# A change to a kernel

A Trainium2 kernel in raw Bass. Each change is traced through the code before it is run; then its result is given, and at the end why.

## The inputs

From the reference program:

~~~python
D_MODEL = 1024
BATCH = 1
SEQ = 1024
DEPTH = 1
GRID_W = 64
CTX_LEN = 256
EPS = 1e-6
POS_BASE = 10000.0
ML_WIDTH = D_MODEL // 2
N_ML_HEADS = 4
ML_HEAD_DIM = ML_WIDTH // N_ML_HEADS
ML_CHUNK = 64
CONV_W = 3
N_ML_GATES = 4 * N_ML_HEADS
GLA_V_WIDTH = D_MODEL - ML_WIDTH
GLA_K_WIDTH = GLA_V_WIDTH // 2
N_GLA_HEADS = 4
GLA_KEY_DIM = GLA_K_WIDTH // N_GLA_HEADS
GLA_VAL_DIM = GLA_V_WIDTH // N_GLA_HEADS
GLA_RANK = 16
GLA_GATE_TAU = 16.0
GLA_CHUNK = 16
N_EXPERTS = 16
EC_FACTOR = 2
D_EXPERT = D_MODEL
OFF_ML_Q = 0
OFF_ML_K = OFF_ML_Q + ML_WIDTH
OFF_ML_V = OFF_ML_K + ML_WIDTH
OFF_ML_O = OFF_ML_V + ML_WIDTH
OFF_ML_G = OFF_ML_O + ML_WIDTH
OFF_GLA_Q = OFF_ML_G + N_ML_GATES
OFF_GLA_K = OFF_GLA_Q + GLA_K_WIDTH
OFF_GLA_V = OFF_GLA_K + GLA_K_WIDTH
OFF_GLA_R = OFF_GLA_V + GLA_V_WIDTH
OFF_GLA_A = OFF_GLA_R + GLA_V_WIDTH
PROJ_WIDTH = OFF_GLA_A + 2 * GLA_RANK
kernel_name = "hybrid_mlstm_gla_ec_moe_prefix_dit"
_drawn_inputs = setup_inputs
def setup_inputs(seed: int = 0) -> dict:
    key = jax.random.key(seed)
    ks = jax.random.split(key, 24)
    D, E, F = D_MODEL, N_EXPERTS, D_EXPERT
    def nrm(k, shape, scale):
        return scale * jax.random.normal(k, shape, jnp.float32)
    gate_base = jnp.repeat(jnp.array([0.0, 3.0, 0.0, 3.0], jnp.float32), N_ML_HEADS)
    return {
        "x": nrm(ks[0], (BATCH, SEQ, D), 1.0),
        "c": nrm(ks[1], (BATCH, D), 1.0),
        "ctx": nrm(ks[2], (BATCH, CTX_LEN, D), 1.0),
        "c_ctx": nrm(ks[3], (D,), 1.0),
        "w_ada": nrm(ks[4], (DEPTH, D, 6 * D), 0.5 * D ** -0.5),
        "b_ada": nrm(ks[5], (DEPTH, 6 * D), 0.02),
        "g_mix_pre": 1.0 + nrm(ks[6], (DEPTH, D), 0.05),
        "g_mix_post": 1.0 + nrm(ks[7], (DEPTH, D), 0.05),
        "g_ffn_pre": 1.0 + nrm(ks[8], (DEPTH, D), 0.05),
        "g_ffn_post": 1.0 + nrm(ks[9], (DEPTH, D), 0.05),
        "w_in": nrm(ks[10], (DEPTH, D, PROJ_WIDTH), D ** -0.5),
        "conv_qk": nrm(ks[11], (DEPTH, CONV_W, 2 * ML_WIDTH), 0.5),
        "b_ml_gates": gate_base + nrm(ks[12], (DEPTH, N_ML_GATES), 0.1),
        "w_gla_a2": nrm(ks[13], (DEPTH, 2, GLA_RANK, GLA_K_WIDTH), GLA_RANK ** -0.5),
        "b_gla_a": nrm(ks[14], (DEPTH, 2, GLA_K_WIDTH), 0.1),
        "g_ml_norm": 1.0 + nrm(ks[15], (DEPTH, ML_WIDTH), 0.05),
        "g_gla_norm": 1.0 + nrm(ks[16], (DEPTH, GLA_V_WIDTH), 0.05),
        "w_out": nrm(ks[17], (DEPTH, D, D), D ** -0.5),
        "w_router": nrm(ks[18], (DEPTH, D, E), D ** -0.5),
        "w_e_gate": nrm(ks[19], (DEPTH, E, D, F), D ** -0.5),
        "w_e_up": nrm(ks[20], (DEPTH, E, D, F), D ** -0.5),
        "w_e_down": nrm(ks[21], (DEPTH, E, F, D), F ** -0.5),
    }
def setup_inputs(seed=0):
    import zlib
    import numpy as np
    out = dict(_drawn_inputs(seed))
    spreads = {}
    factors = {'g_ffn_post': 4.588, 'g_ml_norm': 3.217}
    for name, (base, spread) in spreads.items():
        noise = np.random.default_rng([zlib.crc32(name.encode()), seed]).standard_normal(out[name].shape)
        drawn = base * np.exp(spread * noise) if base else spread * noise
        out[name] = __import__('jax').numpy.asarray(drawn.astype(out[name].dtype))
    for name, factor in factors.items():
        out[name] = (out[name] * factor).astype(out[name].dtype)
    return out
~~~

## The kernel

This version passes the check below. Parts that the changes do not touch are left out, as marked.

~~~python
from contextlib import ExitStack
import numpy as np
import concourse.bass as bass
from concourse import mybir
F32 = mybir.dt.float32
F32R = mybir.dt.float32r
U32 = mybir.dt.uint32
ALU = mybir.AluOpType
ACT = mybir.ActivationFunctionType
AX = mybir.AxisListType
ds = bass.ds
P = 128
D = 1024
SEQ = 1024
CTX = 256
ALL = CTX + SEQ
EPS = 1e-6
GRID_W = 64
POS_BASE = 10000.0
ML_W = 512
NH = 4
HD = 128
GK_W = 256
GV_W = 512
RANK = 16
TAU = 16.0
N_EXP = 16
CAP = 2 * SEQ // N_EXP
F = D
KC = D // P
TC = CTX // P
TL = SEQ // P
TA = TC + TL
UW = 256
OFF_Q, OFF_K, OFF_V, OFF_O, OFF_G = 0, 512, 1024, 1536, 2048
OFF_GQ = OFF_G + 4 * NH
OFF_GK = OFF_GQ + GK_W
OFF_GV = OFF_GK + GK_W
OFF_R = OFF_GV + GV_W
OFF_A = OFF_R + GV_W
# ... lines 41 to 47 left out
NSMALL = _n
COLS = dict(_cols)
ADA_FIRST = list(range(8))
ADA_REST = list(range(8, 24))
IN_UNITS = ["G", "k0", "k1", "q0", "q1", "v0", "v1", "gk", "gq", "gv0", "gv1", "o0", "o1", "r0", "r1"]
STREAM = [("ada", j) for j in ADA_FIRST]
# ... lines 54 to 61 left out
AT = {("in", n): STREAM.index(("in", IN_UNITS.index(n))) for n in IN_UNITS}
AT |= {("ada", j): STREAM.index(("ada", j)) for j in range(24)}
AT |= {("out", j): STREAM.index(("out", j)) for j in range(4)}
PAIRS = {}
# ... lines 66 to 68 left out
TOK_BANKS = 6
BASE = 16512
KB = 1024
AT_SMALL, AT_HT, AT_RING, AT_OUT = BASE, BASE + 13 * KB, BASE + 93 * KB, BASE + 141 * KB
BANK = 512
EV_C0 = 15
ML_T0 = 4
GLA_SCALE = float(GK_W // NH) ** -0.5
LN_HD = 0.5 * float(np.log(HD))
EU = 12
EH = 4
def build(nc, I, out):
    ctx = ExitStack()
    with ctx:
        def at(name, offset, shape, dt=F32):
            return nc.alloc_sbuf_tensor_at(name, shape, dt, offset=offset)
        def sem(name):
            return ctx.enter_context(nc.semaphore(name))
        xn2_dram = nc.dram_tensor("xn2_dram", [SEQ, D], F32).ap()
        acc_dram = nc.dram_tensor("acc_dram", [SEQ, D], F32).ap()
        psum = ctx.enter_context(nc.psum_tensor("psum", [P, 8 * BANK], F32))
        off = [AT_SMALL]
        def small(name, shape, dt=F32):
            t = at(name, off[0], shape, dt)
            off[0] += (int(np.prod(shape[1:])) * 4 + 31) // 32 * 32
            assert off[0] <= AT_HT, off[0] - AT_SMALL
            return t
# ... lines 96 to 99 left out
        modc = small("modc", [P, 6 * KC, 2])
        amix = small("amix", [P, 2, KC])
        cst = small("cst", [P, 3, TA, 2 * NH])
        ssq = small("ssq", [P, 16])
        rstd = small("rstd", [P, 16])
# ... lines 105 to 113 left out
        def col(name):
            a, b = COLS[name]
            return sm[:, a:b]
        h_hi = at("h_hi", AT_HT, [P, KC, ALL], F32R)
        h_lo = at("h_lo", AT_HT + 40 * KB, [P, KC, ALL], F32R)
        raw = [at(f"raw{s}", AT_RING + 8 * KB * s, [P, KC, UW]) for s in range(2)]
        w_hi = [at(f"w_hi{s}", AT_RING + 16 * KB + 8 * KB * s, [P, KC, UW], F32R) for s in range(2)]
        w_lo = [at(f"w_lo{s}", AT_RING + 32 * KB + 8 * KB * s, [P, KC, UW], F32R) for s in range(2)]
        xs = at("xs", AT_OUT, [P, TA, D])
        pos_l = at("pos_l", AT_OUT + 40 * KB, [P, TL, D // 2])
        h32 = at("h32", AT_OUT + 40 * KB, [P, 2, ALL])
        c_st = at("c_st", AT_OUT + 58 * KB, [P, KC, P], F32R)
        c32 = at("c32", AT_OUT + 62 * KB, [P, 2, KC, 2])
        mod_rows = at("mod_rows", AT_OUT + 63 * KB, [P, 2, UW])
        pos_c = at("pos_c", AT_OUT + 56 * KB, [P, D // 2])
        kT = at("kT", AT_OUT, [P, NH, ALL])
        qT = at("qT", AT_OUT + 20 * KB, [P, NH, SEQ])
        rows_na = at("rows_na", AT_OUT + 36 * KB, [P, 2, ALL])
# ... lines 132 to 136 left out
        def ml(name, n):
            return [at(f"{name}{d}", AT_RING + 2 * KB * (2 * n + d), [P, NH, P]) for d in range(2)]
# ... lines 139 to 152 left out
        def stage(j):
            return ht_f[:, KC + j, CTX + 512:ALL]
# ... lines 155 to 160 left out
        def og(t):
            return ht_f[:, KC + t, CTX:CTX + GV_W]
        def gla_bank(d, j, n):
            return psum[:, BANK * (4 * d + j):BANK * (4 * d + j) + n]
# ... lines 165 to 167 left out
        def two_banks(b):
            v = psum[:, b * BANK:(b + 2) * BANK].rearrange("p (b n) -> p b n", b=2)
            return v[:, :, 0:2 * (HD + 1)].rearrange("p b (j e) -> p b j e", j=2)
        kv_ps, num_ps = two_banks(4), two_banks(6)
        modps = psum[:, 7 * BANK:7 * BANK + 12 * KC].rearrange("p (j r) -> p j r", r=2)
        s_small, s_x, s_pos = sem("s_small"), sem("s_x"), sem("s_pos")
        raw_full = [sem("raw_full0"), sem("raw_full1")]
        hi_ready, lo_ready = sem("hi_ready"), sem("lo_ready")
        konst, ones_set = sem("konst"), sem("ones_set")
# ... lines 177 to 179 left out
        ada_rows, ada_evac, ada_cols = sem("ada_rows"), sem("ada_evac"), sem("ada_cols")
        mod1_ready = sem("mod1_ready")
        ssq_done, std_done, xn_ready = sem("ssq_done"), sem("std_done"), sem("xn_ready")
        xt_ready, h32_ready, h_ready, hhi_ready = sem("xt_ready"), sem("h32_ready"), sem("h_ready"), sem("hhi_ready")
# ... lines 184 to 187 left out
        def wait_used(eng, n):
            kind, j = STREAM[n]
            if kind == "ada" and n < 8:
                eng.wait_ge(ada_rows, n + 1)
            elif n <= AT["in", "q1"]:
                eng.wait_ge(tile_mm, 2 * (n - 8) + 2)
            elif kind == "ada":
                eng.wait_ge(ada_rows, j + 1)
            elif kind == "in" and IN_UNITS[j] in ("gk", "gq"):
                eng.wait_ge(tile_mm, 12 if IN_UNITS[j] == "gk" else 14)
            else:
                name = IN_UNITS[j] if kind == "in" else f"out{j}"
                eng.wait_ge(tok_mm, PAIRS[name][0] + PAIRS[name][1])
        def pair_out(eng, p):
            if p < PAIRS["o0"][0]:
                eng.wait_ge(tok_dve if p % 2 else tok_act, p // 2 + 1 if p % 2 == 0 else (p + 1) // 2)
            elif p < PAIRS["r0"][0]:
                eng.wait_ge(tok_dve, 10 + p - PAIRS["o0"][0] + 1)
            elif p < PAIRS["out0"][0]:
                eng.wait_ge(tok_act, 10 + p - PAIRS["r0"][0] + 1)
            else:
                q = p - PAIRS["out0"][0]
                eng.wait_ge(tok_dve if q % 2 else tok_act, 18 + q // 2 + 1)
        def tok_ps(p, r):
            return psum[:, BANK * (p % TOK_BANKS) + UW * r:BANK * (p % TOK_BANKS) + UW * (r + 1)]
        def tokv(p, r):
            return tok_ps(p, r).rearrange("p (h n) -> p h n", n=HD)
# ... lines 215 to 218 left out
        def at_least(eng, s, v):
            if not isinstance(v, int) or v > 0:
                eng.wait_ge(s, v)
        def scan_steps(eng, front, back):
            def args(t):
                i, d = t // 2, t % 2
                if t < ML_T0:
                    return t, None, d, (i if d == 0 else TC - 1 - i)
                return t, t - ML_T0, d, (i if d == 0 else TC + TA - 1 - i)
# ... lines 228 to 242 left out
        def chunk_cols(c):
            return ds(P * c, P)
# ... lines 245 to 304 left out
        def e_ps(b):
            return psum[:, b * BANK:(b + 2) * BANK]
        def quarter(b, q):
            o = BANK * (b + q % 2) + UW * (q // 2)
            return psum[:, o:o + UW]
        block = ctx.enter_context(nc.Block())
        def t_lat(s):
            return psum[:, 2048 * s:2048 * s + SEQ]
        def t_ctx(s):
            return psum[:, 2048 * s + SEQ:2048 * s + ALL]
        def unit_src(kind, j):
            if kind == "ada":
                return I["w_ada"].rearrange("(k p) n -> p k n", p=P)[:, :, UW * j:UW * (j + 1)]
            return I["w_in_units" if kind == "in" else "w_out_units"][j].rearrange("p (k n) -> p k n", k=KC)
        @block.sync
        def _(sp):
            sp.dma_start(sm[:], I["small"]).then_inc(s_small, 16)
            sp.dma_start(xs[:, 0:TC, :], I["ctx"].rearrange("(t p) d -> p t d", p=P)).then_inc(s_x, 16)
            sp.dma_start(xs[:, TC:TA, :], I["x"].rearrange("(t p) d -> p t d", p=P)).then_inc(s_x, 16)
            for half in range(2):
                sp.dma_start(pos_c[64 * half:64 * half + 64, :], I["pos_col"]).then_inc(s_pos, 16)
                sp.dma_start(pos_l[64 * half:64 * half + 64, :, :],
                             I["pos_row"].rearrange("(t h) n -> h t n", h=2)[half].partition_broadcast(64)).then_inc(s_pos, 16)
            def load_unit(n):
                if n >= 2:
                    sp.wait_ge(hi_ready, n - 1)
                    sp.wait_ge(lo_ready, n - 1)
                sp.dma_start(raw[n % 2][:], unit_src(*STREAM[n])).then_inc(raw_full[n % 2], 16)
            for n in range(EV_C0):
                load_unit(n)
            sp.wait_ge(ml_norm, 4)
            for n in range(EV_C0, AT["out", 0]):
# ... lines 337 to 340 left out
            for half in range(2):
                sp.dma_start(pos_c2[64 * half:64 * half + 64, :], I["pos_col"]).then_inc(s_pr, 16)
            sp.wait_ge(yt_mm, KC)
            sp.dma_start(x_res[:], I["x"].rearrange("(t p) d -> p t d", p=P)).then_inc(s_xr, 16)
            sp.wait_ge(hi_ready, len(STREAM))
            sp.wait_ge(lo_ready, len(STREAM))
            for half in range(2):
                sp.dma_start(pos_r2[64 * half:64 * half + 64, :, :],
                             I["pos_row"].rearrange("(t h) n -> h t n", h=2)[half].partition_broadcast(64)).then_inc(s_pr, 16)
            def expert_src(e, u):
                if 4 <= u < 8:
                    c = slice(UW * (u - 4), UW * (u - 3))
                    return I["w_e_up"][ds(e, 1), :, c].rearrange("o (k p) n -> p (o k) n", p=P)
                w = I["w_e_gate"] if u < 4 else I["w_e_down"]
                r = 2 * P * (u % 4)
                return w[ds(e, 1), r:r + 2 * P, :].rearrange("o (k p) n -> p (o k) n", p=P)
            def load_expert_unit(e, u):
                dst = e_raw[u][:].rearrange("p (k n) -> p k n", k=KC if 4 <= u < 8 else 2)
                sp.dma_start(dst, expert_src(e, u)).then_inc(e_full[u], 16)
# ... lines 360 to 366 left out
            sp.wait_ge(zeros_set, 1)
            sp.dma_start(acc_dram.rearrange("(t p) d -> p t d", p=P), zeros[:].unsqueeze(1).to_broadcast([P, TL, D])).then_inc(acc_zeroed, 16)
            sp.wait_ge(lg_mm, TL)
            for u in range(6, EU):
# ... lines 371 to 385 left out
        def _(pool):
            pool.memset(ident[:], 0.0).then_inc(konst, 1)
            pool.memset(mask_add[:], 0.0).then_inc(konst, 1)
            pool.memset(sel_s[:], 0.0).then_inc(konst, 1)
            pool.memset(one_s[:], 0.0).then_inc(konst, 1)
            pool.wait_ge(konst, 4)
            pool.affine_select(out=ident[:], in_=ident[:], compare_op=ALU.not_equal, fill=1.0, base=0,
                               pattern=[[-1, P]], channel_multiplier=1).then_inc(konst, 1)
            pool.affine_select(out=mask_add[:, 0, :], in_=mask_add[:, 0, :], compare_op=ALU.is_ge, fill=-1e30,
                               base=0, pattern=[[1, P]], channel_multiplier=-1).then_inc(konst, 1)
            pool.affine_select(out=mask_add[:, 1, :], in_=mask_add[:, 1, :], compare_op=ALU.is_ge, fill=-1e30,
                               base=0, pattern=[[-1, P]], channel_multiplier=1).then_inc(konst, 1)
            for d in range(2):
                v = sel_s[:, NH * d:NH * d + NH]
                pool.affine_select(out=v, in_=v, compare_op=ALU.not_equal, fill=1.0, base=-32 * d,
                                   pattern=[[-1, NH]], channel_multiplier=1).then_inc(konst, 1)
            v = one_s[:, :]
            pool.affine_select(out=v, in_=v, compare_op=ALU.not_equal, fill=1.0, base=0,
                               pattern=[[-1, 2]], channel_multiplier=1).then_inc(konst, 1)
            pool.wait_ge(konst, 10)
            pool.affine_select(out=v, in_=v, compare_op=ALU.not_equal, fill=1.0, base=-2,
                               pattern=[[-1, 2]], channel_multiplier=1).then_inc(konst, 1)
            pool.wait_ge(stat_ready, 1)
            pool.wait_ge(tok_mm, 10)
            pool.wait_ge(konst, 11)
            pool.memset(ml_c[:], 0.0).then_inc(ml_zero, 1)
            pool.memset(h_ml[:], 0.0).then_inc(ml_zero, 1)
            pool.memset(sel_r[:], 0.0).then_inc(ml_zero, 1)
            pool.wait_ge(ml_zero, 3)
            for d in range(2):
                v = sel_r[:, NH * d:NH * d + NH, :]
                pool.affine_select(out=v, in_=v, compare_op=ALU.not_equal, fill=1.0, base=-32 * d,
                                   pattern=[[-1, NH], [0, P]], channel_multiplier=1).then_inc(ml_zero, 1)
            pool.wait_ge(conv_act, 8)
            def stage_k(t, l, d, c):
                at_least(pool, kt_mm, t - 1)
                pool.tensor_copy(ml_ks[d][:], kT[:, :, chunk_cols(c)]).then_inc(kst_ready, 1)
# ... lines 423 to 425 left out
            pool.memset(ht_f[:, KC:2 * KC, CTX:CTX + GV_W], 0.0)
            pool.memset(ht_f[:, KC:KC + 2, CTX + 512:ALL], 0.0).then_inc(zero_g, 1)
            pool.wait_ge(s_xr, 16)
            pool.wait_ge(s_pr, 64)
            pool.tensor_tensor(x_res[:, :, 0:D // 2], x_res[:, :, 0:D // 2], pos_r2[:], ALU.add).then_inc(pos_added, 1)
            pool.tensor_tensor(x_res[:, :, D // 2:D], x_res[:, :, D // 2:D],
                               pos_c2[:].unsqueeze(1).to_broadcast([P, TL, D // 2]), ALU.add).then_inc(pos_added, 1)
            pool.wait_ge(x1_ready, TL)
            pool.memset(zeros[:], 0.0).then_inc(zeros_set, 1)
            def gather(e, copied, n):
                pool.tensor_copy(tok_g[:], tokens[:, ds(e, 1)]).then_inc(copied, 1)
                pool.wait_ge(h2_stored, 16 * TL)
                pool.wait_ge(copied, n)
                pool.indirect_dma_start(x_tok[:], None, xn2_dram, bass.IndirectOffsetOnAxis(ap=tok_g[:, 0:1], axis=0)).then_inc(gathered, 16)
            def scatter(e):
                pool.wait_ge(y_free, e + 2)
                pool.tensor_copy(tok_s[:], tokens[:, ds(e, 1)]).then_inc(tok_s_ok, 1)
                pool.wait_ge(acc_zeroed, 16)
                pool.wait_ge(tok_s_ok, e + 1)
                pool.indirect_dma_start(acc_dram, bass.IndirectOffsetOnAxis(ap=tok_s[:, 0:1], axis=0), y_exp[:], None,
                                        compute_op=ALU.add).then_inc(scattered, 16)
                pool.wait_ge(scattered, 16 * e + 16)
                pool.nop().then_inc(y_taken, 1)
# ... lines 449 to 457 left out
        def _(act):
            n_act = [0]
            def act_link(ins):
                n_act[0] += 1
                ins.then_inc(act_seq, 1)
                act.wait_ge(act_seq, n_act[0])
            def split_hi(n):
                act.wait_ge(raw_full[n % 2], 16 * (n // 2 + 1))
                if n >= 2:
                    wait_used(act, n - 2)
                act.activation(w_hi[n % 2][:], raw[n % 2][:], ACT.Copy).then_inc(hi_ready, 1)
            act.wait_ge(s_small, 16)
            cc = col("c").rearrange("p (k r) -> p k r", k=KC)
            act.activation(c32[:, 0, :, :], cc, ACT.Silu).then_inc(c_silu, 1)
            act.wait_ge(s_x, 32)
            act.wait_ge(xn_ready, 1)
            for t in range(TA):
                if t >= 2:
                    act.wait_ge(ssq_done, t - 1)
                act.activation(psum[:, 2048 + D * (t % 2):2048 + D * (t % 2 + 1)], xs[:, t, :], ACT.Square,
                               accum_out=ssq[:, t:t + 1]).then_inc(ssq_done, 1)
            act.wait_ge(ssq_done, TA + 1)
            act.activation(rstd[:, 0:TA], ssq[:, 0:TA], ACT.Sqrt).then_inc(std_done, 1)
            def ada_evac_rows(n):
                act.wait_ge(ada_rows, n + 1)
                if n >= 2:
                    act.wait_ge(ada_cols, n - 1)
                act.activation(mod_rows[:, n % 2, :], psum[:, BANK * (n % 2):BANK * (n % 2) + UW], ACT.Copy).then_inc(ada_evac, 1)
            for n in range(8):
                split_hi(n)
                if n:
                    ada_evac_rows(n - 1)
            ada_evac_rows(7)
            split_hi(8)
            act.wait_ge(mod1_ready, 1)
            for k in range(KC):
                act.wait_ge(xt_ready, k + 1)
                if k >= 2:
                    act.wait_ge(h_ready, k - 1)
                s = k % 2
                act.activation(h32[:, s, 0:CTX], t_ctx(s), ACT.Identity, bias=modc[:, k, 1:2],
                               scale=amix[:, 1, k:k + 1])
                act.activation(h32[:, s, CTX:ALL], t_lat(s), ACT.Identity, bias=modc[:, k, 0:1],
                               scale=amix[:, 0, k:k + 1]).then_inc(h32_ready, 1)
                act.wait_ge(h32_ready, k + 1)
                act.activation(h_hi[:, k, :], h32[:, s, :], ACT.Copy).then_inc(hhi_ready, 1)
            def conv_first(i, part, h, has_ctx):
                dst, j = (kT, NH + h) if part else (qT, h)
                act.wait_ge(tile_mm, i + 1)
                w = col("conv")[:, 2 * NH + j:2 * NH + j + 1]
                s = i % 2
                if part:
                    act.activation(dst[:, h, 0:CTX], t_ctx(s), ACT.Copy, scale=w)
                    act.activation(dst[:, h, CTX:ALL], t_lat(s), ACT.Copy, scale=w).then_inc(conv_mid, 1)
                else:
                    act.activation(dst[:, h, :], t_lat(s), ACT.Copy, scale=w).then_inc(conv_mid, 1)
            def conv_silu(i, part, h):
                act.wait_ge(conv_free, i - 1)
                v = (kT if part else qT)[:, h, :]
                act.activation(v, v, ACT.Silu).then_inc(conv_act, 1)
            split_hi(9)
            for t in range(2):
                act.wait_ge(tile_mm, t + 1)
                dst = gate_rows if t == 0 else row_f
                act.activation(dst[:, 0:CTX], t_ctx(t), ACT.Identity, bias=col("b_gates")[:, t:t + 1])
                act.activation(dst[:, CTX:ALL], t_lat(t), ACT.Identity, bias=col("b_gates")[:, t:t + 1]).then_inc(g_free, 1)
            split_hi(10)
            act.wait_ge(g_free, 2)
            act_link(act.activation(row_a[:], row_f[:], ACT.Abs))
            act_link(act.activation(row_a[:], row_a[:], ACT.Exp, scale=-1.0))
            act.activation(row_a[:], row_a[:], ACT.Ln, bias=1.0).then_inc(row_act, 1)
            conv_first(2, 1, 0, True)
            conv_first(3, 1, 1, True)
            act.wait_ge(row_dve, 1)
            act.activation(rows_na[:, 1, :], rows_na[:, 1, :], ACT.Exp).then_inc(row_act, 1)
            act.activation(row_f[:], row_f[:], ACT.Exp).then_inc(row_act, 1)
            act.activation(row_m[:], row_m[:], ACT.Exp, scale=-1.0, bias=ln_hd[:, 0:1]).then_inc(row_act, 1)
            split_hi(11)
            conv_silu(2, 1, 0)
# ... lines 537 to 561 left out
            def ml_front(t, l, d, c):
                act.wait_ge(kt_mm, t + 1)
                at_least(act, kv_mm, t - 1)
                for h in range(NH):
                    i = act.activation(ml_kh[d][:, h, :], kt_ps[:, h, :], ACT.Copy,
                                       scale=cst[:, 1, ds(c, 1), NH * d + h])
                i.then_inc(kh_ready, 1)
                if l is not None:
                    act.wait_ge(d_ready, l + 1)
                    act.activation(ml_w[d][:], ml_w[d][:], ACT.Exp).then_inc(w_ready, 1)
# ... lines 572 to 578 left out
            def small_ada(n):
                kind, j = STREAM[n]
                if kind == "ada":
                    act.wait_ge(ada_rows, j + 1)
                    act.wait_ge(ada_cols, j - 1)
                    act.activation(mod_rows[:, j % 2, :], psum[:, 6 * BANK:6 * BANK + UW], ACT.Copy).then_inc(ada_evac, 1)
# ... lines 585 to 641 left out
            def b_of(dp, l, c):
                return b_ctx[:, dp, chunk_cols(c)] if l is None else ht_f[:, dp, chunk_cols(c)]
# ... lines 644 to 660 left out
            def gla_back(t, l, d, c):
                act.wait_ge(gkv_mm, t + 1)
                for i in range(2):
                    v = gla_bank(d, 2, 4 * HD)[:, 2 * HD * i:2 * HD * (i + 1)]
                    x = act.activation(v, v, ACT.Copy, scale=gcol[:, 4, 2 * d + i, ds(c, 1)])
                x.then_inc(kvs_ready, 1)
# ... lines 667 to 678 left out
            def y_pair(u, q):
                p = PAIRS["out0"][0] + 4 * u + q
                src = psum[:, BANK * (p % TOK_BANKS):BANK * (p % TOK_BANKS + 1)].rearrange("p (r n) -> p r n", r=2)
                return p, src, y_out[:, 2 * q:2 * q + 2, UW * u:UW * (u + 1)]
# ... lines 683 to 713 left out
            def e_split_hi(e, u):
                act.wait_ge(e_full[u], 16 * e + 16)
                act.wait_ge(w_used, EU * e + u + 1)
                act.activation(e_hi[u % EH][:], e_raw[u][:], ACT.Copy).then_inc(e_hi_ok, 1)
            def xt_hi_part(e):
                act.wait_ge(xt_mm, e + 1)
                act.activation(xt_hi[:].rearrange("p k n -> p (k n)"), e_ps(6), ACT.Copy).then_inc(xt_hi_ok, 1)
            def hd_hi_part(e, q):
                act.wait_ge(hd_mm, 4 * e + q + 1)
                act.activation(hd_hi[:, 2 * q:2 * q + 2, :], quarter(0, q).rearrange("p (k n) -> p k n", k=2), ACT.Copy).then_inc(hd_hi_ok, 1)
            def e_split_his(e, units):
                for u in units:
                    e_split_hi(e, u)
            def expert_act(e, last):
# ... lines 728 to 742 left out
                act.wait_ge(y_taken, e + 1)
                act.activation(y_exp[:], e_ps(4), ACT.Copy, scale=gates[:, ds(e, 1)]).then_inc(y_free, 1)
                if not last:
                    e_split_his(e + 1, range(3, 7))
# ... lines 747 to 755 left out
            for j in range(4):
                act.wait_ge(acc_full[j], 16)
                for t in (2 * j, 2 * j + 1):
                    at_least(act, a_ssq, 4 * (j - 1) + 4)
                    act.activation(e_ps(4 + 2 * (t % 2)), acc[:, t, :], ACT.Square, accum_out=ssq[:, t:t + 1]).then_inc(a_ssq, 1)
                act.wait_ge(a_ssq, 4 * j + 3)
                act.activation(rstd[:, 2 * j:2 * j + 2], ssq[:, 2 * j:2 * j + 2], ACT.Sqrt).then_inc(a_ssq, 1)
        @block.vector
        def _(dve):
            n_dve = [0]
            def link(ins):
                n_dve[0] += 1
                ins.then_inc(dve_seq, 1)
                dve.wait_ge(dve_seq, n_dve[0])
            def split_lo(n):
                dve.wait_ge(hi_ready, n + 1)
                dve.tensor_tensor(w_lo[n % 2][:], raw[n % 2][:], w_hi[n % 2][:], ALU.subtract).then_inc(lo_ready, 1)
            link(dve.memset(c_st[:].bitcast(F32), 0.0))
            link(dve.memset(zero_r[:], 0.0))
            dve.wait_ge(c_silu, 1)
            link(dve.tensor_copy(c_st[:, :, 0:2], c32[:, 0, :, :]))
            dve.tensor_tensor(c_st[:, :, 2:4], c32[:, 0, :, :], c_st[:, :, 0:2], ALU.subtract).then_inc(c_ready, 1)
            dve.wait_ge(s_x, 32)
            dve.wait_ge(s_pos, 64)
            dve.tensor_tensor(xs[:, TC:TA, 0:D // 2], xs[:, TC:TA, 0:D // 2], pos_l[:], ALU.add)
            dve.tensor_tensor(xs[:, TC:TA, D // 2:D], xs[:, TC:TA, D // 2:D],
                              pos_c[:].unsqueeze(1).to_broadcast([P, TL, D // 2]), ALU.add).then_inc(xn_ready, 1)
            dve.memset(ln_hd[:], LN_HD).then_inc(ones_set, 1)
            dve.wait_ge(ssq_done, TA)
            dve.tensor_scalar(ssq[:, 0:TA], ssq[:, 0:TA], 1.0 / D, EPS, ALU.mult, ALU.add).then_inc(ssq_done, 1)
            dve.wait_ge(std_done, 1)
            link(dve.reciprocal(rstd[:, 0:TA], rstd[:, 0:TA]))
            for t in range(TA):
                dve.tensor_scalar(xs[:, t, :], xs[:, t, :], rstd[:, t:t + 1], None, ALU.mult).then_inc(xn_ready, 1)
            for n in range(8):
                split_lo(n)
            dve.wait_ge(ada_cols, 8)
            b = col("b_ada")[:, 0:2 * KC].unsqueeze(2).to_broadcast([P, 2 * KC, 2])
            link(dve.tensor_tensor(modc[:, 0:2 * KC, :], modps[:, 0:2 * KC, :], b, ALU.add))
            for r in range(2):
                i = dve.scalar_tensor_tensor(amix[:, r, :], modc[:, KC:2 * KC, r], 1.0, col("g_mix_pre"), ALU.add, ALU.mult)
            i.then_inc(mod1_ready, 1)
            split_lo(8)
            for k in range(KC):
                dve.wait_ge(hhi_ready, k + 1)
                dve.tensor_tensor(h_lo[:, k, :], h32[:, k % 2, :], h_hi[:, k, :], ALU.subtract).then_inc(h_ready, 1)
            split_lo(9)
            link(dve.memset(row_b[:], 0.0))
            link(dve.memset(row_m[:], 0.0))
# ... lines 805 to 1025 left out
            def make_diag(dst, q):
                dve.tensor_tensor(dst[:], ident[:].unsqueeze(1).to_broadcast([P, KC, P]),
                                  vec_c[:, q, :].unsqueeze(2).to_broadcast([P, KC, P]), ALU.mult).then_inc(diag_ready, 1)
# ... lines 1029 to 1095 left out
            def e_split_lo(e, u):
                dve.wait_ge(e_hi_ok, EU * e + u + 1)
                dve.tensor_tensor(e_lo[u][:], e_raw[u][:], e_hi[u % EH][:], ALU.subtract).then_inc(e_lo_ok, 1)
            def xt_lo_part(e):
                dve.wait_ge(xt_hi_ok, e + 1)
                dve.tensor_tensor(xt_lo[:].rearrange("p k n -> p (k n)"), e_ps(6), xt_hi[:].rearrange("p k n -> p (k n)"),
                                  ALU.subtract).then_inc(xt_ok, 1)
            def hid_part(e, q):
                if q == 0:
                    dve.wait_ge(sg_ok, e + 1)
                dve.wait_ge(w_used, EU * e + 4 + q + 1 + EH)
                h = hid[:, UW * q:UW * (q + 1)]
                dve.tensor_tensor(h, h, quarter(2, q), ALU.mult).then_inc(hid_ok, 1)
            def hd_lo_part(e, q):
                dve.wait_ge(hd_hi_ok, 4 * e + q + 1)
                dve.tensor_tensor(hd_lo[:, 2 * q:2 * q + 2, :], quarter(0, q).rearrange("p (k n) -> p k n", k=2),
                                  hd_hi[:, 2 * q:2 * q + 2, :], ALU.subtract).then_inc(hd_ok, 1)
            def e_split_los(e, units):
                for u in units:
                    e_split_lo(e, u)
# ... lines 1116 to 1139 left out
            for j in range(4):
                pr = slice(2 * j, 2 * j + 2)
                dve.wait_ge(a_ssq, 4 * j + 2)
                dve.tensor_scalar(ssq[:, pr], ssq[:, pr], 1.0 / D, EPS, ALU.mult, ALU.add).then_inc(a_ssq, 1)
                dve.wait_ge(a_ssq, 4 * j + 4)
                link(dve.reciprocal(rstd[:, pr], rstd[:, pr]))
                for t in (2 * j, 2 * j + 1):
                    dve.scalar_tensor_tensor(acc[:, t, :], acc[:, t, :], rstd[:, t:t + 1], row_g2[:], ALU.mult, ALU.mult).then_inc(o_mid, 1)
                for t in (2 * j, 2 * j + 1):
                    dve.wait_ge(o_mid, t + 1)
                    dve.tensor_tensor(x_res[:, t, :], x_res[:, t, :], acc[:, t, :], ALU.add).then_inc(o_ready, 1)
        @block.tensor
        def _(pe):
            def unit_ready(n):
                pe.wait_ge(hi_ready, n + 1)
                pe.wait_ge(lo_ready, n + 1)
            pe.wait_ge(c_ready, 1)
            def ada_to_cols(n):
                pe.wait_ge(ada_evac, n + 1)
                for j in range(2):
                    i = pe.matmul(modps[:, 2 * n + j, :], mod_rows[:, n % 2, P * j:P * (j + 1)], one_s[:],
                                  start=True, stop=True)
                i.then_inc(ada_cols, 1)
            pe.wait_ge(konst, 11)
            for n in range(8):
                unit_ready(n)
                if n >= 2:
                    pe.wait_ge(ada_evac, n - 1)
                o = psum[:, BANK * (n % 2):BANK * (n % 2) + UW]
                for k in range(KC):
                    pe.matmul(o, c_st[:, k, :], w_hi[n % 2][:, k, :], start=k == 0, stop=False)
                for k in range(KC):
                    i = pe.matmul(o, c_st[:, k, :], w_lo[n % 2][:, k, :], start=False, stop=k == KC - 1)
                i.then_inc(ada_rows, 1)
                if n:
                    ada_to_cols(n - 1)
            ada_to_cols(7)
            pe.wait_ge(xn_ready, 1 + TA)
            for k in range(KC):
                if k >= 2:
                    pe.wait_ge(h32_ready, k - 1)
                s = k % 2
                for t in range(TA):
                    o = t_ctx(s)[:, P * t:P * (t + 1)] if t < TC else t_lat(s)[:, P * (t - TC):P * (t - TC + 1)]
                    i = pe.transpose(o, xs[:, t, P * k:P * (k + 1)], ident[:])
                i.then_inc(xt_ready, 1)
            pe.wait_ge(h_ready, KC)
            def t_tile(i, n, j, has_ctx):
                s, m = i % 2, n % 2
                c = slice(P * j, P * (j + 1))
                for k in range(KC):
                    for w, h in ((w_hi, h_hi), (w_hi, h_lo), (w_lo, h_hi)):
                        a, z = k == 0 and w is w_hi and h is h_hi, k == KC - 1 and w is w_lo
                        for q in range(2):
                            last = pe.matmul(t_lat(s)[:, BANK * q:BANK * (q + 1)], w[m][:, k, c],
                                             h[:, k, CTX + BANK * q:CTX + BANK * (q + 1)], start=a, stop=z)
                        if has_ctx:
                            last = pe.matmul(t_ctx(s), w[m][:, k, c], h[:, k, 0:CTX], start=a, stop=z)
                return last
            def t_unit(n, i0, has_ctx, free):
                unit_ready(n)
                for j in range(2):
                    if free is not None:
                        pe.wait_ge(free, i0 + j - 1 - (2 if free is conv_free else 0))
                    last = t_tile(i0 + j, n, j, has_ctx)
                    if j == 0:
                        last.then_inc(tile_mm, 1)
                last.then_inc(tile_mm, 1)
# ... lines 1208 to 1309 left out
            def gla_front(t, l, d, c):
                pe.wait_ge(gx_ready, t + 1)
                if l is not None:
                    at_least(pe, a_ready, l - 1)
                    for i in range(2):
                        x = pe.matmul(gla_bank(d, 0, 512)[:, 2 * P * i:2 * P * (i + 1)], kx[d][:, i, :],
                                      qz[d][:, i, :, :], start=True, stop=True)
                    x.then_inc(gst_mm, 1)
                at_least(pe, gkh_ready, t - 1)
                for i in range(2):
                    x = pe.transpose(gla_bank(d, 1, 2 * P)[:, P * i:P * (i + 1)], kx[d][:, i, :], ident[:])
                x.then_inc(gkt_mm, 1)
# ... lines 1322 to 1353 left out
            def row_product(q, d):
                pe.wait_ge(diag_ready, q + 1)
                at_least(pe, rowb_ready, q)
                for b in range(2):
                    i = pe.matmul(psum[:, (6 + b) * BANK:(7 + b) * BANK], ones_m[:], d[:, 4 * b:4 * b + 4, :], start=True, stop=True)
                i.then_inc(row_mm, 1)
# ... lines 1360 to 1367 left out
            def logits(t):
                pe.wait_ge(h2t_ready, t + 1)
                for k in range(KC):
                    i = pe.matmul(psum[:, 2 * BANK + N_EXP * t:2 * BANK + N_EXP * (t + 1)], h2t[:, k, P * t:P * (t + 1)], w_r[:, k, :],
                                  start=k == 0, stop=k == KC - 1)
                i.then_inc(lg_mm, 1)
# ... lines 1374 to 1409 left out
            def x_transposes(e):
                pe.wait_ge(gathered, 16 * e + 16)
                for k in range(KC):
                    i = pe.transpose(e_ps(6)[:, P * k:P * (k + 1)], x_tok[:, P * k:P * (k + 1)], ident[:])
                i.then_inc(xt_mm, 1)
            def hid_transposes(e, q):
                pe.wait_ge(hid_ok, 4 * e + q + 1)
                for j in range(2):
                    c = UW * q + P * j
                    i = pe.transpose(quarter(0, q)[:, P * j:P * (j + 1)], hid[:, c:c + P], ident[:])
                i.then_inc(hd_mm, 1)
# ... lines 1421 to 1442 left out
    def cols(v):
        return v.reshape(-1, P).T
# ... lines 1445 to 1477 left out
def pos_tables():
    quarter = D // 4
    freq = np.power(np.float32(POS_BASE), -np.arange(quarter, dtype=np.float32) / np.float32(quarter)).astype(np.float32)
    r = np.arange(SEQ // GRID_W, dtype=np.float32)[:, None] * freq
    c = np.arange(GRID_W, dtype=np.float32)[:, None] * freq
    return (np.concatenate([np.sin(r), np.cos(r)], -1).astype(np.float32),
            np.concatenate([np.sin(c), np.cos(c)], -1).astype(np.float32))
def arrays_of(inputs):
    a = {k: np.asarray(v) for k, v in inputs.items()}
    w_in_units, w_out_units = unit_arrays(a)
    pos_row, pos_col = pos_tables()
    return {
        "x": np.ascontiguousarray(a["x"][0]), "ctx": np.ascontiguousarray(a["ctx"][0]),
        "small": small_array(a), "w_ada": np.ascontiguousarray(a["w_ada"][0]),
        "w_in_units": w_in_units, "w_out_units": w_out_units, "pos_row": pos_row, "pos_col": pos_col,
        "w_e_gate": np.ascontiguousarray(a["w_e_gate"][0]), "w_e_up": np.ascontiguousarray(a["w_e_up"][0]),
        "w_e_down": np.ascontiguousarray(a["w_e_down"][0]),
    }
def kernel(**inputs):
    import concourse.bacc as bacc
    from concourse.bass_utils import run_bass_kernel_spmd
    nc = bacc.Bacc("TRN2", target_bir_lowering=False, num_devices=1)
    arrays = arrays_of(inputs)
    I = {n: nc.dram_tensor(n, a.shape, mybir.dt.from_np(a.dtype), kind="ExternalInput").ap() for n, a in arrays.items()}
    out = nc.dram_tensor("out", [SEQ, D], F32, kind="ExternalOutput").ap()
    build(nc, I, out)
    r = run_bass_kernel_spmd(nc, [arrays], core_ids=[0])
    return r.results[0]["out"].reshape(1, SEQ, D)
~~~

## The check

Each version is built for the chip and then run in the instruction-level simulator with its race detector on. The run must end, and the outputs must be finite and agree with the reference within bounds. A version can fail by a data race, a semaphore race, a deadlock, NaN or inf, wrong values, a read of memory that it has not written, or a refusal by the build. The simulator fills memory that was never written with NaN and refuses most reads of bytes that still belong to an earlier tile.

## Change 1, to the kernel above

~~~diff
--- before.py
+++ after.py
@@ -75,6 +75,7 @@
 ML_T0 = 4
 GLA_SCALE = float(GK_W // NH) ** -0.5
 LN_HD = 0.5 * float(np.log(HD))
+ACT_SCALED = 4
 EU = 12
 EH = 4
 def build(nc, I, out):
@@ -120,12 +121,14 @@
         w_hi = [at(f"w_hi{s}", AT_RING + 16 * KB + 8 * KB * s, [P, KC, UW], F32R) for s in range(2)]
         w_lo = [at(f"w_lo{s}", AT_RING + 32 * KB + 8 * KB * s, [P, KC, UW], F32R) for s in range(2)]
         xs = at("xs", AT_OUT, [P, TA, D])
-        pos_l = at("pos_l", AT_OUT + 40 * KB, [P, TL, D // 2])
+        ada_raw = [at(f"ada_raw{n}", AT_HT + 8 * KB * n, [P, KC, UW]) for n in range(8)]
         h32 = at("h32", AT_OUT + 40 * KB, [P, 2, ALL])
         c_st = at("c_st", AT_OUT + 58 * KB, [P, KC, P], F32R)
         c32 = at("c32", AT_OUT + 62 * KB, [P, 2, KC, 2])
         mod_rows = at("mod_rows", AT_OUT + 63 * KB, [P, 2, UW])
-        pos_c = at("pos_c", AT_OUT + 56 * KB, [P, D // 2])
+        pos_c = at("pos_c", AT_HT + 64 * KB, [P, D // 2])
+        pos_r = at("pos_r", AT_HT + 66 * KB, [P, D // 2])
+        grid_sel = at("grid_sel", AT_HT + 68 * KB, [P, TL, 2, GRID_W])
         kT = at("kT", AT_OUT, [P, NH, ALL])
         qT = at("qT", AT_OUT + 20 * KB, [P, NH, SEQ])
         rows_na = at("rows_na", AT_OUT + 36 * KB, [P, 2, ALL])
@@ -170,7 +173,10 @@
             return v[:, :, 0:2 * (HD + 1)].rearrange("p b (j e) -> p b j e", j=2)
         kv_ps, num_ps = two_banks(4), two_banks(6)
         modps = psum[:, 7 * BANK:7 * BANK + 12 * KC].rearrange("p (j r) -> p j r", r=2)
-        s_small, s_x, s_pos = sem("s_small"), sem("s_x"), sem("s_pos")
+        s_small, s_ctx, s_pos = sem("s_small"), sem("s_ctx"), sem("s_pos")
+        s_x = [sem(f"s_x{j}") for j in range(4)]
+        ada_full = [sem(f"ada_full{n}") for n in range(8)]
+        grid_ok, pos_mm, scaled = sem("grid_ok"), sem("pos_mm"), sem("scaled")
         raw_full = [sem("raw_full0"), sem("raw_full1")]
         hi_ready, lo_ready = sem("hi_ready"), sem("lo_ready")
         konst, ones_set = sem("konst"), sem("ones_set")
@@ -312,6 +318,7 @@
             return psum[:, 2048 * s:2048 * s + SEQ]
         def t_ctx(s):
             return psum[:, 2048 * s + SEQ:2048 * s + ALL]
+        ada_ps = psum[:, 3 * BANK:3 * BANK + UW]
         def unit_src(kind, j):
             if kind == "ada":
                 return I["w_ada"].rearrange("(k p) n -> p k n", p=P)[:, :, UW * j:UW * (j + 1)]
@@ -319,18 +326,24 @@
         @block.sync
         def _(sp):
             sp.dma_start(sm[:], I["small"]).then_inc(s_small, 16)
-            sp.dma_start(xs[:, 0:TC, :], I["ctx"].rearrange("(t p) d -> p t d", p=P)).then_inc(s_x, 16)
-            sp.dma_start(xs[:, TC:TA, :], I["x"].rearrange("(t p) d -> p t d", p=P)).then_inc(s_x, 16)
+            sp.dma_start(pos_r[0:SEQ // GRID_W, :], I["pos_row"]).then_inc(s_pos, 16)
             for half in range(2):
                 sp.dma_start(pos_c[64 * half:64 * half + 64, :], I["pos_col"]).then_inc(s_pos, 16)
-                sp.dma_start(pos_l[64 * half:64 * half + 64, :, :],
-                             I["pos_row"].rearrange("(t h) n -> h t n", h=2)[half].partition_broadcast(64)).then_inc(s_pos, 16)
+            def load_ada(n):
+                sp.dma_start(ada_raw[n][:], unit_src("ada", n)).then_inc(ada_full[n], 16)
+            load_ada(0)
+            sp.dma_start(xs[:, 0:TC, :], I["ctx"].rearrange("(t p) d -> p t d", p=P)).then_inc(s_ctx, 16)
+            for j in range(4):
+                sp.dma_start(xs[:, TC + 2 * j:TC + 2 * j + 2, :],
+                             I["x"][2 * P * j:2 * P * (j + 1), :].rearrange("(t p) d -> p t d", p=P)).then_inc(s_x[j], 16)
+            for n in range(1, 8):
+                load_ada(n)
             def load_unit(n):
-                if n >= 2:
+                if n >= 10:
                     sp.wait_ge(hi_ready, n - 1)
                     sp.wait_ge(lo_ready, n - 1)
                 sp.dma_start(raw[n % 2][:], unit_src(*STREAM[n])).then_inc(raw_full[n % 2], 16)
-            for n in range(EV_C0):
+            for n in range(8, EV_C0):
                 load_unit(n)
             sp.wait_ge(ml_norm, 4)
             for n in range(EV_C0, AT["out", 0]):
@@ -399,6 +412,11 @@
                 v = sel_s[:, NH * d:NH * d + NH]
                 pool.affine_select(out=v, in_=v, compare_op=ALU.not_equal, fill=1.0, base=-32 * d,
                                    pattern=[[-1, NH]], channel_multiplier=1).then_inc(konst, 1)
+            pool.memset(grid_sel[:], 0.0).then_inc(grid_ok, 1)
+            pool.wait_ge(grid_ok, 1)
+            v = grid_sel[:].rearrange("p t h w -> p (t h) w")
+            pool.affine_select(out=v, in_=v, compare_op=ALU.not_equal, fill=1.0, base=0,
+                               pattern=[[-1, 2 * TL], [0, GRID_W]], channel_multiplier=1).then_inc(grid_ok, 1)
             v = one_s[:, :]
             pool.affine_select(out=v, in_=v, compare_op=ALU.not_equal, fill=1.0, base=0,
                                pattern=[[-1, 2]], channel_multiplier=1).then_inc(konst, 1)
@@ -462,45 +480,54 @@
                 ins.then_inc(act_seq, 1)
                 act.wait_ge(act_seq, n_act[0])
             def split_hi(n):
-                act.wait_ge(raw_full[n % 2], 16 * (n // 2 + 1))
+                if n < 8:
+                    act.wait_ge(ada_full[n], 16)
+                    src = ada_raw[n]
+                else:
+                    act.wait_ge(raw_full[n % 2], 16 * (n // 2 - 3))
+                    src = raw[n % 2]
                 if n >= 2:
                     wait_used(act, n - 2)
-                act.activation(w_hi[n % 2][:], raw[n % 2][:], ACT.Copy).then_inc(hi_ready, 1)
+                act.activation(w_hi[n % 2][:], src[:], ACT.Copy).then_inc(hi_ready, 1)
             act.wait_ge(s_small, 16)
             cc = col("c").rearrange("p (k r) -> p k r", k=KC)
             act.activation(c32[:, 0, :, :], cc, ACT.Silu).then_inc(c_silu, 1)
-            act.wait_ge(s_x, 32)
-            act.wait_ge(xn_ready, 1)
+            split_hi(0)
             for t in range(TA):
+                if t < TC:
+                    act.wait_ge(s_ctx, 16)
+                else:
+                    act.wait_ge(xn_ready, t - TC + 1)
                 if t >= 2:
                     act.wait_ge(ssq_done, t - 1)
-                act.activation(psum[:, 2048 + D * (t % 2):2048 + D * (t % 2 + 1)], xs[:, t, :], ACT.Square,
-                               accum_out=ssq[:, t:t + 1]).then_inc(ssq_done, 1)
+                act.activation(h32[:, t % 2, 0:D], xs[:, t, :], ACT.Square, accum_out=ssq[:, t:t + 1]).then_inc(ssq_done, 1)
+            split_hi(1)
             act.wait_ge(ssq_done, TA + 1)
             act.activation(rstd[:, 0:TA], ssq[:, 0:TA], ACT.Sqrt).then_inc(std_done, 1)
             def ada_evac_rows(n):
                 act.wait_ge(ada_rows, n + 1)
                 if n >= 2:
                     act.wait_ge(ada_cols, n - 1)
-                act.activation(mod_rows[:, n % 2, :], psum[:, BANK * (n % 2):BANK * (n % 2) + UW], ACT.Copy).then_inc(ada_evac, 1)
-            for n in range(8):
+                act.activation(mod_rows[:, n % 2, :], ada_ps, ACT.Copy).then_inc(ada_evac, 1)
+            for n in range(2, 8):
+                ada_evac_rows(n - 2)
                 split_hi(n)
-                if n:
-                    ada_evac_rows(n - 1)
+                if n == 2:
+                    act.wait_ge(scaled, 1)
+                    for t in range(TA - ACT_SCALED, TA):
+                        act.activation(xs[:, t, :], xs[:, t, :], ACT.Copy, scale=rstd[:, t:t + 1]).then_inc(scaled, 1)
+            ada_evac_rows(6)
             ada_evac_rows(7)
-            split_hi(8)
             act.wait_ge(mod1_ready, 1)
             for k in range(KC):
                 act.wait_ge(xt_ready, k + 1)
-                if k >= 2:
-                    act.wait_ge(h_ready, k - 1)
                 s = k % 2
-                act.activation(h32[:, s, 0:CTX], t_ctx(s), ACT.Identity, bias=modc[:, k, 1:2],
+                act.activation(h_hi[:, k, 0:CTX], t_ctx(s), ACT.Identity, bias=modc[:, k, 1:2],
                                scale=amix[:, 1, k:k + 1])
-                act.activation(h32[:, s, CTX:ALL], t_lat(s), ACT.Identity, bias=modc[:, k, 0:1],
-                               scale=amix[:, 0, k:k + 1]).then_inc(h32_ready, 1)
-                act.wait_ge(h32_ready, k + 1)
-                act.activation(h_hi[:, k, :], h32[:, s, :], ACT.Copy).then_inc(hhi_ready, 1)
+                act.activation(h_hi[:, k, CTX:ALL], t_lat(s), ACT.Identity, bias=modc[:, k, 0:1],
+                               scale=amix[:, 0, k:k + 1]).then_inc(hhi_ready, 1)
+                if k == 2:
+                    split_hi(8)
             def conv_first(i, part, h, has_ctx):
                 dst, j = (kT, NH + h) if part else (qT, h)
                 act.wait_ge(tile_mm, i + 1)
@@ -769,25 +796,31 @@
                 dve.wait_ge(dve_seq, n_dve[0])
             def split_lo(n):
                 dve.wait_ge(hi_ready, n + 1)
-                dve.tensor_tensor(w_lo[n % 2][:], raw[n % 2][:], w_hi[n % 2][:], ALU.subtract).then_inc(lo_ready, 1)
+                dve.tensor_tensor(w_lo[n % 2][:], (ada_raw[n] if n < 8 else raw[n % 2])[:], w_hi[n % 2][:],
+                                  ALU.subtract).then_inc(lo_ready, 1)
             link(dve.memset(c_st[:].bitcast(F32), 0.0))
             link(dve.memset(zero_r[:], 0.0))
             dve.wait_ge(c_silu, 1)
             link(dve.tensor_copy(c_st[:, :, 0:2], c32[:, 0, :, :]))
             dve.tensor_tensor(c_st[:, :, 2:4], c32[:, 0, :, :], c_st[:, :, 0:2], ALU.subtract).then_inc(c_ready, 1)
-            dve.wait_ge(s_x, 32)
-            dve.wait_ge(s_pos, 64)
-            dve.tensor_tensor(xs[:, TC:TA, 0:D // 2], xs[:, TC:TA, 0:D // 2], pos_l[:], ALU.add)
-            dve.tensor_tensor(xs[:, TC:TA, D // 2:D], xs[:, TC:TA, D // 2:D],
-                              pos_c[:].unsqueeze(1).to_broadcast([P, TL, D // 2]), ALU.add).then_inc(xn_ready, 1)
+            split_lo(0)
+            for t in range(TL):
+                dve.wait_ge(s_x[t // 2], 16)
+                dve.wait_ge(s_pos, 48)
+                dve.wait_ge(pos_mm, t + 1)
+                v = xs[:, TC + t, :]
+                dve.tensor_tensor(v[:, 0:D // 2], v[:, 0:D // 2], psum[:, BANK * (t % 2):BANK * (t % 2 + 1)], ALU.add)
+                dve.tensor_tensor(v[:, D // 2:D], v[:, D // 2:D], pos_c[:], ALU.add).then_inc(xn_ready, 1)
             dve.memset(ln_hd[:], LN_HD).then_inc(ones_set, 1)
             dve.wait_ge(ssq_done, TA)
             dve.tensor_scalar(ssq[:, 0:TA], ssq[:, 0:TA], 1.0 / D, EPS, ALU.mult, ALU.add).then_inc(ssq_done, 1)
+            split_lo(1)
             dve.wait_ge(std_done, 1)
-            link(dve.reciprocal(rstd[:, 0:TA], rstd[:, 0:TA]))
-            for t in range(TA):
-                dve.tensor_scalar(xs[:, t, :], xs[:, t, :], rstd[:, t:t + 1], None, ALU.mult).then_inc(xn_ready, 1)
-            for n in range(8):
+            dve.reciprocal(rstd[:, 0:TA], rstd[:, 0:TA]).then_inc(scaled, 1)
+            dve.wait_ge(scaled, 1)
+            for t in range(TA - ACT_SCALED):
+                dve.tensor_scalar(xs[:, t, :], xs[:, t, :], rstd[:, t:t + 1], None, ALU.mult).then_inc(scaled, 1)
+            for n in range(2, 8):
                 split_lo(n)
             dve.wait_ge(ada_cols, 8)
             b = col("b_ada")[:, 0:2 * KC].unsqueeze(2).to_broadcast([P, 2 * KC, 2])
@@ -795,10 +828,18 @@
             for r in range(2):
                 i = dve.scalar_tensor_tensor(amix[:, r, :], modc[:, KC:2 * KC, r], 1.0, col("g_mix_pre"), ALU.add, ALU.mult)
             i.then_inc(mod1_ready, 1)
-            split_lo(8)
             for k in range(KC):
                 dve.wait_ge(hhi_ready, k + 1)
-                dve.tensor_tensor(h_lo[:, k, :], h32[:, k % 2, :], h_hi[:, k, :], ALU.subtract).then_inc(h_ready, 1)
+                s = k % 2
+                dve.scalar_tensor_tensor(h32[:, s, 0:CTX], t_ctx(s), amix[:, 1, k:k + 1], h_hi[:, k, 0:CTX],
+                                         ALU.mult, ALU.subtract)
+                dve.scalar_tensor_tensor(h32[:, s, CTX:ALL], t_lat(s), amix[:, 0, k:k + 1], h_hi[:, k, CTX:ALL],
+                                         ALU.mult, ALU.subtract).then_inc(h32_ready, 1)
+                dve.wait_ge(h32_ready, k + 1)
+                dve.tensor_scalar(h_lo[:, k, 0:CTX], h32[:, s, 0:CTX], modc[:, k, 1:2], None, ALU.add)
+                dve.tensor_scalar(h_lo[:, k, CTX:ALL], h32[:, s, CTX:ALL], modc[:, k, 0:1], None, ALU.add).then_inc(h_ready, 1)
+                if k == 3:
+                    split_lo(8)
             split_lo(9)
             link(dve.memset(row_b[:], 0.0))
             link(dve.memset(row_m[:], 0.0))
@@ -1160,29 +1201,43 @@
                     i = pe.matmul(modps[:, 2 * n + j, :], mod_rows[:, n % 2, P * j:P * (j + 1)], one_s[:],
                                   start=True, stop=True)
                 i.then_inc(ada_cols, 1)
-            pe.wait_ge(konst, 11)
-            for n in range(8):
+            def ada_unit(n):
                 unit_ready(n)
-                if n >= 2:
-                    pe.wait_ge(ada_evac, n - 1)
-                o = psum[:, BANK * (n % 2):BANK * (n % 2) + UW]
+                if n:
+                    pe.wait_ge(ada_evac, n)
                 for k in range(KC):
-                    pe.matmul(o, c_st[:, k, :], w_hi[n % 2][:, k, :], start=k == 0, stop=False)
+                    pe.matmul(ada_ps, c_st[:, k, :], w_hi[n % 2][:, k, :], start=k == 0, stop=False)
                 for k in range(KC):
-                    i = pe.matmul(o, c_st[:, k, :], w_lo[n % 2][:, k, :], start=False, stop=k == KC - 1)
+                    i = pe.matmul(ada_ps, c_st[:, k, :], w_lo[n % 2][:, k, :], start=False, stop=k == KC - 1)
                 i.then_inc(ada_rows, 1)
-                if n:
-                    ada_to_cols(n - 1)
-            ada_to_cols(7)
-            pe.wait_ge(xn_ready, 1 + TA)
-            for k in range(KC):
+            def x_block(k):
+                s = k % 2
                 if k >= 2:
                     pe.wait_ge(h32_ready, k - 1)
-                s = k % 2
                 for t in range(TA):
                     o = t_ctx(s)[:, P * t:P * (t + 1)] if t < TC else t_lat(s)[:, P * (t - TC):P * (t - TC + 1)]
                     i = pe.transpose(o, xs[:, t, P * k:P * (k + 1)], ident[:])
                 i.then_inc(xt_ready, 1)
+            pe.wait_ge(konst, 11)
+            ada_unit(0)
+            pe.wait_ge(grid_ok, 2)
+            pe.wait_ge(s_pos, 48)
+            rows = slice(0, SEQ // GRID_W)
+            for t in range(TL):
+                if t >= 2:
+                    pe.wait_ge(xn_ready, t - 1)
+                pe.matmul(psum[:, BANK * (t % 2):BANK * (t % 2 + 1)], grid_sel[rows, t, :, :], pos_r[rows, :],
+                          start=True, stop=True).then_inc(pos_mm, 1)
+            for n in range(1, 8):
+                ada_unit(n)
+                ada_to_cols(n - 1)
+                if n == 5:
+                    pe.wait_ge(scaled, 1 + TA)
+                    x_block(0)
+                    x_block(1)
+            ada_to_cols(7)
+            for k in range(2, KC):
+                x_block(k)
             pe.wait_ge(h_ready, KC)
             def t_tile(i, n, j, has_ctx):
                 s, m = i % 2, n % 2
~~~

### Trace

1. Hunks in diff order.
 - `ACT_SCALED = 4` is added.
 - `ada_raw[0..7]`, `pos_c`, `pos_r` and `grid_sel` are placed over `AT_HT`, and `pos_l` goes.
 - New semaphores are `s_ctx`, `s_x[4]`, `ada_full[8]`, `grid_ok`, `pos_mm` and `scaled`. `ada_ps` is PSUM bank 3.
 - Sync loads the position rows once, `x` in four parts and the eight ada units separately.
 - Pool builds `grid_sel`.
 - ACT has a new `split_hi` source, Square into `h32`, four in-place scalings of `xs`, and `h_hi` straight from PSUM.
 - DVE adds positions from PSUM, scales six tiles, and makes `h_lo` in two steps.
 - PE gets `ada_unit`, position matmuls, and `x_block(0)` and `x_block(1)` between ada units.

2. Addresses, relative to `AT_HT`. `ada_raw` takes 8 × 8 KB, 0 to 64. `pos_c` takes 64 to 66, `pos_r` 66 to 68, and `grid_sel` 8·2·64·4 = 4096 bytes, 68 to 72. `h_hi` is 0 to 40 and `h_lo` 40 to 80. Can `h_hi` be written while an ada unit is still needed? ACT's first `h_hi` write follows `act.wait_ge(mod1_ready, 1)`, which DVE raises after `dve.wait_ge(ada_cols, 8)`. PE raises that only after unit 7, which needed `hi_ready` and `lo_ready` of 8. All eight raw units have been read by then. `pos_c` was read by DVE earlier. `pos_r` and `grid_sel` were read by matmuls whose `pos_mm` DVE waited for. The overlay is ordered.

3. Position values. `affine_select` fills 1 where p − i = 0, with i over 16 and 64 repeats. Output partition m of tile t therefore takes row 2t + m//64, which is (128t + m)//64. For t = 0 these are rows 0 and 1, for t = 7 rows 14 and 15. Operands are `grid_sel[rows, t, :, :]`, 16 partitions by 128 columns, and `pos_r[rows, :]`, 16 by 512, so the output is 512 fp32, one bank. Are the operands written? PE waits `grid_ok` 2 and `s_pos` 48. Three DMAs raise `s_pos` by 16, so 48 means all have landed; the Trainium skill's DMA page says only the full count does. Both operands are F32 and the selector holds only 0 and 1, so each sum has a single nonzero term.

4. Banks 0 and 1 in that loop. Matmul t writes bank t % 2 after `pe.wait_ge(xn_ready, t - 1)`. At t = 2 it needs 1, so tile 0 has been added; at t = 7 it needs 6, so tile 5 is done. DVE reads bank t % 2 after `pos_mm` ≥ t + 1. PE works in the other bank meanwhile. The PSUM collision rule is met.

5. Banks once transposes mix with ada work. `x_block(0)` writes columns 0 to 1279, banks 0, 1 and 2. `x_block(1)` writes 2048 to 3327, banks 4, 5 and 6. `ada_ps` is bank 3 and `modps` bank 7. ACT evacuates bank 3 only after `ada_rows` n + 1, and PE refills it only after `pe.wait_ge(ada_evac, n)`. No two users meet in a bank, and an ada group's zero region contains no other open group.

6. Deadlock walk.
 - PE: unit 0, eight position matmuls, units 1 to 5, blocks 0 and 1, units 6 and 7, blocks 2 to 7.
 - ACT: `split_hi(0)`, ten Squares, `split_hi(1)`, Sqrt, `ada_evac_rows(0)`, `split_hi(2)`, four scalings, and so on.
 - DVE: `split_lo(0)`, eight adds, statistics, `split_lo(1)`, reciprocal, six scalings, `split_lo(2..7)`.
 
 Squares of the `x` tiles need DVE's adds, which need PE's matmuls, which follow unit 0, which needs the first split, `c_ready` 1 and `konst` 11. Unit 1 needs `ada_evac` 1, issued by ACT after Sqrt. Sqrt needs `ssq_done` 11, whose last increment comes before DVE's `split_lo(1)`. Unit 2 needs split 2: ACT wants `ada_rows` 1, DVE comes after its scalings. Middle trip: `split_hi(5)` needs `ada_rows` 4 and evacuation 3 needs `ada_cols` 2; PE gives both before unit 5. At n = 5 PE waits `scaled` 11, and every scaling precedes ACT's third evacuation and DVE's third split, so it cannot circle. Last trip: evacuation 7 needs `ada_rows` 8 and `ada_cols` 6, both available.

7. Can `scaled` be met by different increments? The value 1 can come only from the reciprocal, since DVE and ACT both wait for 1 before adding. Then six DVE and four ACT increments make 11, and PE waits for the full `1 + TA`. Nothing waits on an intermediate value.

8. Tiles of `xs`. DVE scales tiles 0 to 5, ACT 6 to 9. DVE has waited for `ssq_done` 10, hence every Square. ACT's Square of tile t waited `xn_ready` t − 1, or `s_ctx` for tiles 0 and 1. The two sets are disjoint. ACT reads `rstd` only after the reciprocal's increment.

9. Square now writes `h32[:, t % 2, 0:D]`, 40 to 50 KB in `AT_OUT`. `pos_l` no longer lives there; `c_st` starts at 58 KB. DVE's later writes of `h32` follow `hhi_ready`, raised after all Squares on ACT, whose queue is strict FIFO by the Trainium skill. This closes.

10. The new split. ACT writes `h_hi` as scale·x + bias rounded to F32R. DVE computes x·amix − `h_hi`, waits `h32_ready` k + 1, then adds the bias into `h_lo`. The sum reconstructs the same value to about fp32 rounding. `scalar_tensor_tensor` has one PSUM tensor, one SBUF tensor and a [P, 1] SBUF scalar, all from partition 0, so the one-PSUM-input rule holds. Is `amix` visible to DVE, which wrote it with no link? `hhi_ready` 1 follows ACT's wait on `mod1_ready`, raised by that write's last instruction.

11. Slot reuse. `x_block(k)` waits `h32_ready` k − 1, meaning DVE has read block k − 2. DVE had waited for ACT's `hhi_ready` of it. For k = 2 the count 1 names block 0; for k = 7 the count 6 names block 5. `h32` slot k % 2 is rewritten by DVE after a wait on block k + 1's later subtraction on its in-order queue. The next tiles start after `h_ready` 8.

12. Ring counts. Units 8 and 9 load into fresh `raw` slots; `split_hi(8)` wants 16·(4 − 3) = 16, unit 10 wants 32. Load 10 waits `hi_ready` and `lo_ready` of 9, which covers unit 8. `split_hi(8)` after k = 2 waits `ada_rows` 7, unit 6's use of `w_hi[0]`. DVE's `split_lo(8)` after k = 3 needs `hi_ready` 9, which ACT gives before its k = 3. No circle. The left-out load lines 337 to 340 are not judged.

13. Other counts. `konst` is unchanged at 11, because `grid_sel` uses `grid_ok`. `ada_evac`, `ada_cols`, `h_ready` and `hhi_ready` still end at 8. Hidden buffer placements are unseen; the printed ones conflict nowhere.

14. Weighing: no printed line gives a fault. The riskiest new access is ACT writing `h_hi` over `ada_raw`, closed by `act.wait_ge(mod1_ready, 1)` behind `dve.wait_ge(ada_cols, 8)`. The remaining doubt is hidden lines and the builder's view of the three-dimensional stationary operand. The forecast is a pass.

Verdict before the run: it passes the check (chance of passing: 85 in 100).

### Result

The version passed the check.

## Why change 1 passed

A near version failed with a data race:

~~~text
PsumBankConflict: PSUM bank conflict (core 0): Activation READ(psum) and the earlier PE WRITE(psum) both use PSUM bank 7, partitions 0-31, and nothing orders them: the earlier instruction is PE instruction #42 and engine Activation is only synchronized with PE instructions through #40.
Prior Instruction I-3308 :  PE Matmult out=[dt.float32@psum_set+3586:[[4096, 128], [1, 2]]] in=[dt.float32@one_s_64_set:[[2, 128], [1, 2]], dt.float32@mod_rows_87_set+128:[[512, 128], [1, 128]]] start_tensor_calc=True stop_tensor_calc=True tile_size=(128, 128) tile_position=(0, 0)  update:S[ada_cols]++1
[cut]
~~~

From that version to this one:

~~~diff
--- before.py
+++ after.py
@@ -319,7 +319,5 @@
         def t_ctx(s):
             return psum[:, 2048 * s + SEQ:2048 * s + ALL]
-        def ada_ps(n):
-            o = 3 * BANK if n % 2 == 0 else 7 * BANK + UW
-            return psum[:, o:o + UW]
+        ada_ps = psum[:, 3 * BANK:3 * BANK + UW]
         def unit_src(kind, j):
             if kind == "ada":
@@ -511,5 +509,5 @@
                 if n >= 2:
                     act.wait_ge(ada_cols, n - 1)
-                act.activation(mod_rows[:, n % 2, :], ada_ps(n), ACT.Copy).then_inc(ada_evac, 1)
+                act.activation(mod_rows[:, n % 2, :], ada_ps, ACT.Copy).then_inc(ada_evac, 1)
             for n in range(2, 8):
                 ada_evac_rows(n - 2)
@@ -1206,10 +1204,10 @@
             def ada_unit(n):
                 unit_ready(n)
-                if n >= 2:
-                    pe.wait_ge(ada_evac, n - 1)
+                if n:
+                    pe.wait_ge(ada_evac, n)
                 for k in range(KC):
-                    pe.matmul(ada_ps(n), c_st[:, k, :], w_hi[n % 2][:, k, :], start=k == 0, stop=False)
+                    pe.matmul(ada_ps, c_st[:, k, :], w_hi[n % 2][:, k, :], start=k == 0, stop=False)
                 for k in range(KC):
-                    i = pe.matmul(ada_ps(n), c_st[:, k, :], w_lo[n % 2][:, k, :], start=False, stop=k == KC - 1)
+                    i = pe.matmul(ada_ps, c_st[:, k, :], w_lo[n % 2][:, k, :], start=False, stop=k == KC - 1)
                 i.then_inc(ada_rows, 1)
             def x_block(k):
~~~

The place most likely to break was where the ada results sit in PSUM while PE fills `modps`, which starts bank 7. All eight units now use `ada_ps`, bank 3. `ada_unit(n)` refills it only after `pe.wait_ge(ada_evac, n)`, the evacuation of unit n − 1, and ACT reads it only after `ada_rows` n + 1. Until that evacuation is done PE writes only other banks: the position matmuls after unit 0 use banks 0 and 1, `ada_to_cols(n - 1)` after each later unit uses bank 7, and `x_block(0)` and `x_block(1)` after unit 5 use banks 0 to 2 and 4 to 6.

The near version alternated units, with odd ones at `7 * BANK + UW`. Its message names a write at psum+3586, which is 7·512 + 2, from `mod_rows` offset 128: the second matmul of `ada_to_cols(0)`. PE had 16 + 8 + 16 = 40 matmuls up to the end of unit 1, so ACT's evacuation of unit 1, released by `ada_rows` 2, is synchronized only through #40. Numbers 41 and 42 are `ada_to_cols(0)`, which no wait orders with that read of bank 7. The ACT read is not printed in the message, so unit 1 is likely rather than named.

The deciding rule comes from the message and the Trainium skill's PSUM page: accesses by two engines collide by bank and 32-partition quadrant, even on disjoint columns.

On a chip. No chip run of this version is shown, and a pass in the simulator leaves that open.

The trace in hindsight. The forecast was right. Step 5 decided it: bank 3 for `ada_ps`, bank 7 for `modps`, and `pe.wait_ge(ada_evac, n)`. Step 14 ranked another access, `h_hi` over `ada_raw`, as riskiest.

Step 13 is false where it says "`ada_evac`, `ada_cols`, `h_ready` and `hhi_ready` still end at 8". The value 8 holds for the first eight units; `small_ada` increments `ada_evac` again for later ones, and its wait on `ada_cols` j − 1 goes beyond 8 as well.

The pass settles the doubt about the three-dimensional stationary operand, since the build accepted `grid_sel[rows, t, :, :]`, and the hidden buffer placements as far as the check sees them. Steps 12 and 13 leave left-out lines unjudged and say so.

To carry over. When a change moves matmul outputs between PSUM banks, list for each bank the other engine's read and the PE writes issued after the increment that releases that read. Disjoint columns of a bank do not protect them.
